# A change to a kernel

A Trainium2 kernel in raw Bass. Each change is traced through the code before it is run; then its result is given, and at the end why.

## The inputs

From the reference program:

~~~python
D_MODEL = 1024
BATCH = 1
SEQ = 256
DEPTH = 1
CHUNK = 64
N_META = 16
Q_BLOCK = 128
EPS = 1e-6
GLA_HEADS = 4
GLA_DK = 64
GLA_DV = 128
GLA_GATE_RANK = 16
GLA_TAU = 16.0
GLA_QK = GLA_HEADS * GLA_DK
GLA_VW = GLA_HEADS * GLA_DV
MLA_HEADS = 4
MLA_Q_RANK = 256
MLA_KV_RANK = 128
MLA_NOPE = 128
MLA_ROPE = 64
MLA_V = 128
MLA_OUT = MLA_HEADS * MLA_V
ROPE_BASE = 10000.0
D_MIX = GLA_VW + MLA_OUT
IN_WIDTHS = (GLA_QK, GLA_QK, GLA_VW, GLA_VW, GLA_GATE_RANK, MLA_Q_RANK, MLA_KV_RANK, MLA_ROPE)
D_IN = sum(IN_WIDTHS)
N_GROUPS = 8
EXPERTS_PER_GROUP = 8
N_EXPERTS = N_GROUPS * EXPERTS_PER_GROUP
TOP_K = 2
D_EXPERT = 512
MOE_BLOCK = 128
DEPTH_2 = 2
N_MEM = 256
N_MIXERS = 2
D_MIX_2 = D_MODEL
XA_HEADS = 4
XA_HEAD_DIM = D_MODEL // 16
D_XA = XA_HEADS * XA_HEAD_DIM
D_TOK = D_MIX_2 - D_XA
CONV_WIDTH = 3
ML_HEADS = 4
ML_HEAD_DIM = D_TOK // ML_HEADS
ML_CHUNK = 64
QK_CONV_WIDTH = 4
D_FF = 256 * int(math.ceil(8 * D_MODEL / 3 / 256))
LN_EPS = 1e-5
def setup_inputs(seed=0):
    out = dict(first_inputs(seed))
    for name, value in second_inputs(seed + 1).items():
        if name != "x":
            out[name + "_2"] = value
    return out
def setup_inputs(seed=0):
    import zlib
    import numpy as np
    out = dict(_drawn_inputs(seed))
    spreads = {}
    factors = {'gla_out_norm': 17.936,
     'mla_q_norm': 5.203,
     'mla_kv_norm': 6.314,
     'router_group_b': 33.719,
     'router_expert_b': 21.985,
     'head_norm_g_2': 29.938,
     'gla_b_a': 3.688,
     'ffn_norm': 7.242}
    for name, (base, spread) in spreads.items():
        noise = np.random.default_rng([zlib.crc32(name.encode()), seed]).standard_normal(out[name].shape)
        drawn = base * np.exp(spread * noise) if base else spread * noise
        out[name] = __import__('jax').numpy.asarray(drawn.astype(out[name].dtype))
    for name, factor in factors.items():
        out[name] = (out[name] * factor).astype(out[name].dtype)
    return out
~~~

## The kernel

This version passes the check below. Parts that the changes do not touch are left out, as marked.

~~~python
import numpy as np
from contextlib import ExitStack
import concourse.bass as bass
from concourse import mybir
F32 = mybir.dt.float32
I32 = mybir.dt.int32
ALU = mybir.AluOpType
ACT = mybir.ActivationFunctionType
AX = mybir.AxisListType
P = 128
D = 1024
KD = D // P
S = 256
TT = S // P
META = 16
# ... lines 16 to 21 left out
GH, DK, DV = 4, 64, 128
# ... lines 23 to 28 left out
NG, EG, NE, DE = 8, 8, 64, 512
SLOT = 32
FAR = 65536.0
QUAD = P // SLOT
# ... lines 33 to 36 left out
OVER_QUADS = -(-OVER_BLOCKS // QUAD)
OVER_AT = QUADS // 2
SLOTS = 8
XCHUNKS = 3 * NE
XH, XD = 4, 64
NM = 256
# ... lines 43 to 51 left out
        self.sem, self.n = sem, 0
# ... lines 53 to 65 left out
def mid(ap, n):
    return ap.unsqueeze(2).broadcast_to([ap.shape[0], ap.shape[1], n])
def rep(ap, n):
    return ap.unsqueeze(1).broadcast_to([ap.shape[0], n, ap.shape[1]])
# ... lines 70 to 73 left out
def expert_chunk(K, c):
    q, j = divmod(c, 3 * QUAD)
    if c >= XCHUNKS - QUAD:
        return K.dram["expert_w_down"][0, QUAD * q:QUAD * (q + 1)].rearrange("e (p k) n -> p e k n", p=P)[:, :, 2 * (j % 2):2 * (j % 2) + 2, 512 * (j % QUAD // 2):512 * (j % QUAD // 2 + 1)]
    return K.dram[("expert_w_gate", "expert_w_up", "expert_w_down")[j // QUAD]][0, QUAD * q + j % QUAD].rearrange("(p k) n -> p (k n)", p=P)
# ... lines 79 to 103 stand in the diff
            sem("f_a_" + n) for n in ("norm", "proj", "gla", "mla", "mem", "route"))
        self.v_u, self.v_ut, self.v_gla, self.v_mla, self.v_route = (sem("f_v_" + n) for n in ("u", "ut", "gla", "mla", "route"))
    def sync(self, sp):
        K, M, Y, ld, dram = self.K, self.M, self.Y, self.ld, self.dram
        w_in = dram["w_in"][0].rearrange("(k p) n -> p k n", p=P)
        wqb = dram["mla_w_qb"][0].rearrange("(k p) (h n) -> k p h n", p=P, h=MH)
        def params(dst, src):
            sp.dma_start(dst, src).then_inc(ld["params"], 16)
        for t in range(TT):
            sp.dma_start(K.h[:, t, :], dram["x"][0, t * P:(t + 1) * P, :]).then_inc(ld[f"x{t}"], 16)
        sp.dma_start(M.Wa[:, :, 0:ROPE], w_in[:, :, C_KR:C_KR + ROPE]).then_inc(ld["a"], 16)
        sp.dma_start(M.Wa[:, :, ROPE:ROPE + RANK], w_in[:, :, C_A:C_A + RANK]).then_inc(ld["a"], 16)
        sp.dma_start(M.Wlat[:, :, :], w_in[:, :, C_QL:C_QL + QR + KVR]).then_inc(ld["lat"], 16)
        sp.dma_start(M.Wk[:, :, :], w_in[:, :, C_K:C_K + GH * DK]).then_inc(ld["k"], 16)
        sp.dma_start(M.Wq[:, :, :], w_in[:, :, C_Q:C_Q + GH * DK]).then_inc(ld["q"], 16)
        sp.dma_start(M.Wv[:, :, :], w_in[:, :, C_V:C_V + GH * DV]).then_inc(ld["v"], 16)
# ... lines 120 to 124 left out
        for half in range(2):
            lo = half * ROPE
            for dst, src in ((slice(META, L), slice(0, S)), (slice(0, META), slice(S, L))):
                params(M.cos[lo:lo + ROPE, dst], dram["rope_cos"][:, src])
# ... lines 129 to 136 stand in the diff
        sp.wait_ge(self.turned, 4)
        sp.dma_start(Y.mem[:, :, :], dram["mem_2"][0].rearrange("(t p) d -> p t d", p=P)).then_inc(ld["mem"], 16)
        sp.dma_start(K.wout[:, :, :], dram["w_out"][0].rearrange("(k p) n -> p k n", p=P)).then_inc(ld["out"], 16)
        sp.wait_ge(self.proj, PROJ["r"])
# ... lines 141 to 161 stand in the diff
        us = M.uT[:, :, META:L]
        def group(o, lhs, rhs):
            for k in range(KD):
                i = pe.matmul(o, lhs(k), rhs(k), start=(k == 0), stop=(k == KD - 1))
            return i
        pe.wait_ge(self.made, 1)
# ... lines 168 to 181 left out
        pe.wait_ge(ld["a"], 32)
        pe.wait_ge(self.v_ut, 5)
        group(ps[0:ROPE + RANK, 5, 0:L], lambda k: M.Wa[:, k, :], lambda k: uS[:, k, :]).then_inc(self.proj, 1)
        pe.wait_ge(ld["lat"], 16)
        group(ps[:, 6, 0:L], lambda k: M.Wlat[:, k, QR:QR + KVR], lambda k: uS[:, k, :]).then_inc(self.proj, 1)
# ... lines 187 to 281 left out
        def scores(qt, bank, n):
            for hh in range(MH):
# ... lines 284 to 288 left out
                if hh % 2:
                    i.then_inc(self.mla, 1)
        pe.wait_ge(self.a_mem, 4)
        pe.wait_ge(self.made, 4)
        scores(0, lambda hh: (6 + hh // 2, (hh % 2) * S), META + P)
        pe.wait_ge(self.a_gla, A_GLA["att"])
        pe.wait_ge(self.a_gla, A_GLA["r"])
# ... lines 296 to 306 stand in the diff
        for t in range(TT):
            for hh in range(GH):
# ... lines 309 to 315 left out
        for qt in range(TT):
# ... lines 317 to 322 left out
            i.then_inc(self.mla, 1)
# ... lines 324 to 339 left out
        i.then_inc(self.mla, 1)
        pe.wait_ge(ld["out"], 16)
        pe.wait_ge(self.v_gla, V_GLA["y"])
# ... lines 343 to 387 stand in the diff
        elif q == 3:
            for k in range(KD):
                i = pe.matmul(ps[:, 7, 0:NM], Y.wk00[:, k, :], Y.memT[:, k, :], start=(k == 0), stop=(k == KD - 1))
# ... lines 391 to 395 left out
        i.then_inc(self.mem, 1)
    def blocks(self, pe):
        K, M, ps = self.K, self.M, self.ps
        pe.wait_ge(self.v_route, V_ROUTE["cmp"])
        pe.matmul(ps[0:1, 7, 0:OVER_QUADS * QUAD], K.ones[0:NE, 0:1], M.cmp[:, :], start=True, stop=True).then_inc(self.route, 1)
    def scalar(self, a):
        K, M, Y, ps, ld, dram = self.K, self.M, self.Y, self.ps, self.ld, self.dram
        def copy(dst, src, sem, **kw):
            a.activation(dst, src, ACT.Copy, **kw).then_inc(sem, 1)
        two = lambda b, n: ps[:, b:b + 2, 0:n]
        a.dma_start(M.hM[:, :], dram["meta_tokens"]).then_inc(ld["meta"], 16)
        a.dma_start(M.mixg[:, :], dram["mix_norm"][0].rearrange("(k p) -> p k", p=P), allow_slow_non_contiguous=True).then_inc(ld["meta"], 16)
        a.wait_ge(self.shown, 1)
# ... lines 409 to 411 left out
        for t in range(TT):
            a.wait_ge(ld[f"x{t}"], 16)
# ... lines 414 to 418 left out
        small = ((M.wa2[:, :], dram["gla_w_a2"][0]), (M.ba[:, :], dram["gla_b_a"][0].rearrange("(n p) -> p n", p=P)),
# ... lines 420 to 422 left out
        for dst, src in small:
# ... lines 424 to 465 left out
        for half in range(2):
# ... lines 467 to 491 left out
        a.wait_ge(self.mla, MLA["pt0"])
        a.wait_ge(self.made, 5)
        copy(M.pTa[:, :, 0:P], ps[:, 6, :].rearrange("p (h t) -> p h t", h=MH), self.a_mla)
        copy(M.pTm[0:META, :, 0:P], ps[0:META, 7, :].rearrange("p (h t) -> p h t", h=MH), self.a_mla)
        a.wait_ge(self.mla, MLA["pt1"])
# ... lines 497 to 503 left out
        for n in range(2):
            a.activation(M.rinv[:, 2 * n:2 * n + 2, :], M.rinv[:, 2 * n:2 * n + 2, :], ACT.Exp, scale=-0.5).then_inc(self.a_gla, 1)
# ... lines 506 to 512 stand in the diff
        for t in range(TT):
# ... lines 514 to 526 stand in the diff
        if q == 3:
            i = a.activation(K.memk[:, 0, 0, :], ps[:, 7, 0:NM], ACT.Copy)
        elif q == 1:
# ... lines 530 to 533 left out
    def vector(self, v):
        K, M, ps, ld = self.K, self.M, self.ps, self.ld
        c = lambda i: K.vc(v, i)
        G8 = lambda ap, n: ap.unsqueeze(2).broadcast_to([P, TT, n])
        natural = lambda t, b: ps[:, 2 * t + b, :].rearrange("p (k n) -> p k n", k=4)
# ... lines 539 to 542 left out
        v.memset(K.eps[:, 0:1], EPS).then_inc(self.shown, 1)
        for t in range(TT):
            v.wait_ge(self.a_norm, t + 1)
            c(v.reciprocal(M.rs[:, t:t + 1], M.rs[:, t:t + 1]))
            v.tensor_scalar(K.u[:, t, :], K.h[:, t, :], M.rs[:, t:t + 1], None, ALU.mult).then_inc(self.v_u, 1)
        v.wait_ge(self.a_norm, 3)
        c(v.reciprocal(M.rsM[:, :], M.rsM[:, :]))
        v.tensor_scalar(M.uM[:, :], M.hM[:, :], M.rsM[:, :], None, ALU.mult).then_inc(self.v_u, 1)
# ... lines 551 to 619 left out
        def highest(n, src):
            v.wait_ge(self.mla, MLA["s0"] + n)
# ... lines 622 to 637 left out
        v.wait_ge(self.masked, 3)
# ... lines 639 to 642 left out
        for n in range(2):
            v.wait_ge(self.a_gla, A_GLA["rinv"] + n)
# ... lines 645 to 669 stand in the diff
        def first_hot(out, val, top):
            c(v.tensor_tensor(M.tmp8[:, :, :], val, G8(top, EG), ALU.is_ge))
# ... lines 672 to 679 left out
        c(v.tensor_reduce(M.m1[:, :], M.sel[:, :, :], AX.X, ALU.max))
        first_hot(M.h1[:, :, :], M.sel[:, :, :], M.m1[:, :])
        c(v.scalar_tensor_tensor(out=M.sel[:, :, :], in0=M.h1[:, :, :], scalar=-BIG, in1=M.sel[:, :, :], op0=ALU.mult, op1=ALU.add))
# ... lines 683 to 693 stand in the diff
        c(v.tensor_tensor(M.t0[:, :], M.t0[:, :], M.gp[:, :], ALU.mult))
        c(v.reciprocal(K.gate[:, 0, :], M.t0[:, :]))
        c(v.tensor_tensor(K.gate[:, 1, :], K.gate[:, 0, :], M.ee[:, :], ALU.mult))
# ... lines 697 to 705 stand in the diff
    def marked(self, v, pos, slot):
        K, M = self.K, self.M
        at = [M.gtm[:, 0:2 * TT * NE // (RANKS - 1) + 1, :].rearrange("p e r -> p (e r)")[:, n * TT * NE:(n + 1) * TT * NE]
# ... lines 709 to 713 left out
            i = v.tensor_reduce(slot[:, n, :], at[n], AX.X, ALU.add)
        K.vc(v, i)
# ... lines 716 to 728 stand in the diff
        c(v.tensor_tensor(M.e64[0:NE, 0, :], M.ends[0:NE, :], K.ident[0:NE, 0:NE], ALU.mult))
        c(v.tensor_reduce(M.ecol[:, :], M.e64[0:NE, 0, :], AX.X, ALU.add))
        v.tensor_scalar(M.cmp[:, :], K.iota[0:NE, 0:OVER_QUADS * QUAD], M.ecol[:, 0:1], None, ALU.is_ge).then_inc(self.v_route, 1)
    def table(self, v):
        K, M, ps = self.K, self.M, self.ps
        v.wait_ge(self.route, ROUTE["be"])
        v.tensor_scalar(K.table[:, 0:OVER_QUADS * QUAD], ps[0:1, 7, 0:OVER_QUADS * QUAD], float(NE - 1), None, ALU.min).then_inc(self.v_route, 1)
    def gpsimd(self, g):
        K, M = self.K, self.M
        K.pc(g, g.memset(K.ident[:, :], 0.0))
        g.affine_select(out=K.ident[:, :], in_=K.ident[:, :], compare_op=ALU.not_equal, fill=1.0, base=0, pattern=[[-1, P]],
                        channel_multiplier=1).then_inc(self.made, 1)
        g.wait_ge(self.made, 1)
# ... lines 742 to 754 left out
        K.pc(g, g.affine_select(out=K.earlier[:, :], in_=K.ones[:, :], compare_op=ALU.is_gt, fill=0.0, base=0, pattern=[[1, P]],
                                channel_multiplier=-1))
# ... lines 757 to 790 left out
class Experts:
    def __init__(self, K, E, N, X, front):
        sem = K.sem
        self.front = front
        self.K, self.E, self.N, self.X, self.nc, self.ps = K, E, N, X, K.nc, K.ps
        self.spent = sem("e_spent")
# ... lines 797 to 802 left out
        self.half = [sem(f"e_half{n}") for n in range(QUAD)]
# ... lines 804 to 813 left out
    def sync(self, sp):
        K, E = self.K, self.E
        src = [K.dram["expert_w_" + kind][0].rearrange("e (p k) n -> e p (k n)", p=P) for kind in ("gate", "up", "down")]
        for c in range(SLOTS, XCHUNKS):
# ... lines 818 to 831 left out
            dst = E.W[:, c % SLOTS, :]
            if c < 2 * SLOTS:
                if c % QUAD == 0:
                    for x in range(2):
                        sp.wait_ge(self.early, 2 * QUAD * (c // QUAD - 2) + QUAD * (x + 1))
                        for n in range(c, c + QUAD):
                            sp.dma_start(E.W[:, n % SLOTS, x * D:(x + 1) * D], expert_chunk(K, n)[:, x * D:(x + 1) * D])\
                              .then_inc(E.arrived[n % SLOTS], 16)
                sp.wait_ge(self.spent, c - SLOTS + 1)
                sp.dma_start(dst[:, 2 * D:4 * D], expert_chunk(K, c)[:, 2 * D:4 * D]).then_inc(E.arrived[c % SLOTS], 16)
                continue
            if c < XCHUNKS - QUAD:
                if c % QUAD == 0:
                    sp.wait_ge(self.spent, c - SLOTS + QUAD)
                    sp.dma_start(E.W[:, c % SLOTS:c % SLOTS + QUAD, :], expert_four(K, c)).then_inc(E.arrived[c % SLOTS], 16)
            else:
                sp.wait_ge(self.spent, c - SLOTS + 1)
                dst = dst.rearrange("p (e k n) -> p e k n", e=QUAD, k=2)
                for k in range(2):
                    sp.dma_start(dst[:, :, k, :], expert_chunk(K, c)[:, :, k, :]).then_inc(self.half[c % QUAD] if k else E.arrived[c % SLOTS], 16)
    def tensor(self, pe):
        K, E, N, ps = self.K, self.E, self.N, self.ps
        def gather(sem=None):
# ... lines 855 to 860 left out
            return i
        def turn_mix():
# ... lines 863 to 869 stand in the diff
                for j in range(QUAD):
                    i = pe.matmul(ps[SLOT * j:SLOT * (j + 1), b, :], E.xT[:, x, k, SLOT * j:SLOT * (j + 1)],
# ... lines 872 to 877 stand in the diff
                for c in range(2):
                    for j in range(QUAD):
                        i = pe.matmul(ps[SLOT * j:SLOT * (j + 1), 2 + c, :], E.hT[:, f, SLOT * j:SLOT * (j + 1)],
                                      E.W[:, slot0 + j, f * D + c * 512:f * D + (c + 1) * 512], start=(f == 0), stop=(f == 3))
            return i
        def out_of_slice(c, m, f2):
            w = E.W[:, c % SLOTS, :].rearrange("p (e k n) -> p e k n", e=QUAD, k=2)
            for k in range(2):
                if k == 0:
                    pe.wait_ge(E.arrived[c % SLOTS], 16 * (c // SLOTS + 3) if c % QUAD == 0 else 80)
                else:
                    pe.wait_ge(self.half[c % QUAD], 16)
# ... lines 890 to 892 left out
            i.then_inc(self.spent, 1)
# ... lines 894 to 905 left out
        def pick(q):
            if q == 0:
                pe.wait_ge(self.front.a_route, 4)
            pe.wait_ge(self.select, q + 1)
            if q >= 2:
                pe.wait_ge(self.summed, TT * (q - 1))
# ... lines 912 to 917 stand in the diff
            pe.wait_ge(E.arrived[c % SLOTS], 16 * (c // SLOTS + 1 + 2 * (c >= SLOTS)))
        def wait_four(c):
            for n in range(QUAD if c < 2 * SLOTS else 1):
                wait_chunk(c + n)
        pick(0)
# ... lines 923 to 931 stand in the diff
                self.front.late_memory(pe, q)
            if q == 0:
                self.front.blocks(pe)
            if q == 4:
                pe.wait_ge(self.ld_ln, 80)
                pe.wait_ge(self.front.v_route, V_ROUTE["table"])
                pe.transpose(ps[:, 7, 0:104], N.lnr[:, :], K.ident[0:104, 0:104])
                pe.transpose(ps[:, 7, 104:170], N.cqr[:, :], K.ident[0:66, 0:66]).then_inc(self.ln_mm, 1)
            wait_four(at + QUAD)
            into(1, (at + QUAD) % SLOTS, q % 2, first=(q == 0)).then_inc(self.spent, QUAD)
# ... lines 942 to 944 left out
            if q < QUADS - 1:
                wait_four(at + 2 * QUAD)
                out_of((at + 2 * QUAD) % SLOTS).then_inc(self.spent, QUAD)
            else:
                pe.wait_ge(self.mix_out, QUADS)
# ... lines 950 to 986 left out
    def scalar(self, a):
        K, E, N, ps, dram = self.K, self.E, self.N, self.ps, self.K.dram
        def mix_copy(x):
            return a.activation(E.mixT[:, x, :, :], ps[:, 6, 0:TT * P].rearrange("p (t n) -> p t n", t=TT), ACT.Copy)
        def mix_out(q):
# ... lines 992 to 1035 left out
        K, E, N, ps = self.K, self.E, self.N, self.ps
# ... lines 1037 to 1049 left out
        K, E, N, ps = self.K, self.E, self.N, self.ps
# ... lines 1051 to 1133 left out
RING = 8
FPOS = 3 * NFC
AT_CONV = FPOS
AT_FFN = [0, FPOS + 14, 2 * FPOS + 14, 3 * FPOS + 31]
# ... lines 1138 to 1152 left out
def whole(K, M, E, N, X, Y, out):
    nc, ps, sem, dram, h = K.nc, K.ps, K.sem, K.dram, K.h
# ... lines 1155 to 1157 left out
    arrived = [sem(f"s_arrived{n}") for n in range(RING)]
# ... lines 1159 to 1162 left out
    front = Front(K, M, E, Y)
    moe = Experts(K, E, N, X, front)
    W = X.ring
# ... lines 1166 to 1174 left out
    E, QE = CW - 1, QW - 1
# ... lines 1176 to 1188 left out
    with nc.Block() as block:
# ... lines 1190 to 1227 left out
        def _(pe):
# ... lines 1229 to 1244 left out
            def ffn(n, j):
                at, t0, t1 = AT_FFN[n], slice(0, P), slice(P, S)
# ... lines 1247 to 1328 left out
            def group(i, bank):
                wait_chunk(pe, i)
                for f2 in range(2):
                    for k in range(KD):
                        mm = pe.matmul(ps[:, bank, f2 * S:(f2 + 1) * S], w8(i)[:, k, f2 * P:(f2 + 1) * P], N.xT[:, k, :],
                                       start=(k == 0), stop=(k == KD - 1))
                mm.then_inc(s["spent"], 1)
# ... lines 1336 to 1400 left out
                tile_group(at, 0, 1).then_inc(s["spent"], 1)
                tile_group(at + 1, 1, 1).then_inc(s["spent"], 1)
# ... lines 1403 to 1423 left out
            def lstm():
# ... lines 1425 to 1438 left out
                tile_group(at, 1, 1).then_inc(s["spent"], 1)
                tile_group(at + 1, 2, 1).then_inc(s["spent"], 1)
# ... lines 1441 to 1482 left out
                for st in range(TT):
                    for hh in range(HH):
                        A = PART[hh][0]
# ... lines 1486 to 1528 left out
        def _(a):
# ... lines 1530 to 1541 left out
            def spread(j, t):
                a.wait_ge(s["turned"], 4 * j + 2 * t + 2)
                for k in range(4):
                    src = ps[:, turned_at(j, t) + 1, k * P:(k + 1) * P]
                    dst = N.xT[:, 4 + k, t * P:(t + 1) * P]
                    if j:
                        i = a.activation(dst, src, ACT.Identity, scale=gT(j, 4 + k), bias=bT(j, 4 + k))
                    else:
                        i = a.activation(dst, src, ACT.Copy, scale=gT(j, 4 + k))
                i.then_inc(s["xt_a"], 1)
# ... lines 1552 to 1637 left out
        def _(v):
# ... lines 1639 to 1655 left out
            def spread(j, t):
                v.wait_ge(s["turned"], 4 * j + 2 * t + 1)
                for k in range(4):
                    src = ps[:, turned_at(j, t), k * P:(k + 1) * P]
                    dst = N.xT[:, k, t * P:(t + 1) * P]
                    if j:
                        i = v.tensor_scalar(dst, src, gT(j, k), bT(j, k), ALU.mult, ALU.add)
                    else:
                        i = v.tensor_scalar(dst, src, gT(j, k), None, ALU.mult)
                i.then_inc(s["xt_v"], 1)
# ... lines 1666 to 1683 left out
            def merged(n, j, scale, last):
                add = lambda t, m, x: K.vc.mark(v.scalar_tensor_tensor(out=h[:, t, m * 512:(m + 1) * 512], in0=x, scalar=scale,
# ... lines 1686 to 1747 left out
            def weight_sums(n, x):
# ... lines 1749 to 1757 left out
                if x < 2 * NFC:
                    o, w = o.rearrange("p j (k f) -> p j k f", k=4), w8(i)
                    a11, a12, a21, a22 = w[:, 0:4, 0:P], w[:, 4:8, 0:P], w[:, 0:4, P:FC], w[:, 4:8, P:FC]
                    first = K.vc.mark(v.tensor_tensor(o[:, 0], a21, a22, ALU.add))
# ... lines 1762 to 1765 left out
                else:
                    w = w2(i)
                    b11, b12, b21, b22 = w[:, 0, 0:512], w[:, 0, 512:D], w[:, 1, 0:512], w[:, 1, 512:D]
                    first = K.vc.mark(v.tensor_tensor(o[:, 0], b12, b11, ALU.subtract))
# ... lines 1770 to 1773 left out
            def token_sums(n, j):
# ... lines 1775 to 1777 left out
                first = K.vc.mark(v.tensor_tensor(N.xs[:, 0], b12, b11, ALU.subtract))
# ... lines 1779 to 1782 left out
            def ffn(n, j):
                at = AT_FFN[n]
                def post(cc):
# ... lines 1786 to 1796 left out
                    one = N.p1[:, cc % 2, :, :]
# ... lines 1798 to 1810 left out
                def hidden_sums(cc):
# ... lines 1812 to 1815 left out
                    first = K.vc.mark(v.tensor_tensor(o[:, 0], x[:, 1], x[:, 3], ALU.add))
# ... lines 1817 to 2015 left out
def place(nc, into, prefix, at, end, **shapes):
    for name, (shape, dt) in shapes.items():
        into.tiles[name] = nc.alloc_sbuf_tensor_at(prefix + name, list(shape), dt, offset=at)
        at += -(-int(np.prod(shape[1:])) * 4 // 32) * 32
        assert at <= end, (name, at - end)
    return at
def f(*shape):
    return (shape, F32)
def network(nc, dram, out):
    K = Kit()
    K.nc, K.dram = nc, dram
    with ExitStack() as ctx:
        K.sem = lambda name: ctx.enter_context(nc.semaphore(name))
        K.vc, K.ac, K.pc = Chain(K.sem("v_chain")), Chain(K.sem("a_chain")), Chain(K.sem("p_chain"))
        K.ps = ctx.enter_context(nc.psum_tensor("banks", [P, 8, 512], F32))
# ... lines 2031 to 2037 left out
        at = place(nc, K, "c_", c1, end, memv=f(P, 2, TT, XH * XD))
        N, E, M, X, Y = Kit(), Kit(), Kit(), Kit(), Kit()
        at = place(nc, N, "n_", at, end, lnT=f(P, 170), stats=f(P, TT, 2, 6), mv=f(P, TT, 2), root=f(P, TT), ss=f(P, 2, TT), warm=f(P, 1))
        at = place(nc, K, "k_", at, end, gate=f(P, 2, TT), slot=f(P, 2, TT), slotq=f(P, QUADS, 2 * TT),
                   table=((1, OVER_QUADS * QUAD + 1), I32))
        work = place(nc, E, "e_", at, end, fng=f(P, KD))
        A = end - SLOTS * 16384
        T = [A + n * 16384 for n in range(SLOTS)]
        place(nc, E, "e_", A, end, W=f(P, SLOTS, 4 * D))
        place(nc, X, "x_", A, T[4], ring=f(P, RING, KD * FC))
        low = place(nc, K, "k_", work, A, u=f(P, TT, D))
        E.arrived = [K.sem(f"e_arrived{n}") for n in range(SLOTS)]
        M.fng = E.fng
# ... lines 2051 to 2055 left out
        place(nc, M, "p_", T[6], end, hM=f(META, D), uM=f(META, D), uT=f(P, KD, L), qT=f(P, 2, S), kT=f(P, 2, L), gx=f(P, 2, L), ge=f(P, 2, L),
              gl=f(P, 2, L), gb=f(P, 2, L), keep=f(P, 2, L))
        place(nc, M, "q_", T[0], T[1], kn=f(P, MH, L), qn=f(P, MH, S), vv=f(P, TT, MH * MV))
# ... lines 2059 to 2065 stand in the diff
        place(nc, M, "p_", c1, c1 + 4096, sqkv=f(P, L), krS=f(ROPE, L), rt=f(ROPE, L))
        w0 = place(nc, M, "w_", low, A, v=f(P, TT, GH * DV), qz=f(P, 2, 2, S))
        w1 = place(nc, M, "w_", w0, A, wqn=f(P, 2, MH, NOPE))
        w2 = place(nc, M, "w_", w1, A, vM=f(P, GH * DV), kem=f(P, 2, 4, 2 * META))
        w3 = place(nc, M, "w_", w2, A, wqr=f(P, 2, MH, ROPE), wqs=f(P, 2, MH, ROPE), wkvb=f(P, 1024), cos=f(P, L), sin=f(P, L), qlT=f(P, 2, S),
                   kvT=f(P, L))
        k0 = low + 35 * 1024 + 512
        place(nc, M, "w_", k0 - 2624, k0, wr=f(P, KD, NG + NE), br=f(P, NG + NE))
# ... lines 2074 to 2082 stand in the diff
        place(nc, M, "p_", k0, w4, rk=f(P, L), rq=f(P, S))
        place(nc, M, "q_", k0, w4, junk2=f(P, D))
        place(nc, M, "p_", w5, A, rtq=f(P, 2, S), rtc=f(P, 2, S))
        place(nc, M, "q_", w2, w3, qr=f(ROPE + 1, MH, S))
        n0 = place(nc, E, "e_", low, A, one=f(P, 4, TT, P), pick=f(P, TT, P), mix=f(P, TT, P), mixT=f(P, 2, TT, P))
        n1 = place(nc, E, "e_", n0, A, act=f(P, DE), hid=f(P, DE), xT=f(P, 2, KD, P), hT=f(P, 4, P))
        place(nc, E, "e_", n0, n1, y=f(P, D))
        late = w5 - 12288
# ... lines 2091 to 2097 stand in the diff
        place(nc, N, "n_", A - 4096, A, g=f(P, D))
        n1 = place(nc, X, "x_", low, A, b=f(P, D))
        place(nc, X, "x_", work, low, xT=f(P, KD, S))
# ... lines 2101 to 2120 left out
def rotary_tables():
    pos = np.concatenate([META + np.arange(S), np.arange(META)]).astype(np.float32)
# ... lines 2123 to 2126 left out
def kernel(**inputs):
# ... lines 2128 to 2132 left out
    dram = {name: nc.dram_tensor("in_" + name, a.shape, mybir.dt.from_np(a.dtype), kind="ExternalInput").ap()
# ... lines 2134 to 2138 left out
~~~

## The check

Each version is built for the chip and then run in the instruction-level simulator with its race detector on. The run must end, and the outputs must be finite and agree with the reference within bounds. A version can fail by a data race, a semaphore race, a deadlock, NaN or inf, wrong values, a read of memory that it has not written, or a refusal by the build. The simulator fills memory that was never written with NaN and refuses most reads of bytes that still belong to an earlier tile.

## Change 1, to the kernel above

~~~diff
--- before.py
+++ after.py
@@ -79,25 +79,25 @@
 def counts(*names):
     return {name: n + 1 for n, name in enumerate(names)}
 SCALE = float(NOPE + ROPE) ** -0.5
-N_PARAMS = 22
+N_PARAMS = 23
 WARM = 12
 PROJ = counts("a", "kv", "ql", "gate", "k0", "okv", "oql", "k1", "q", "v0", "v1", "vm", "r0", "r")
 GLA = counts("ket", "att0", "att", "u0", "u1", "u2", "u3", "o", "on0", "on1")
 MLA = counts("kn0", "kn1", "rope", "qn", "vv", "vvm", "s0", "s1", "s2", "s3", "pt0", "pt1", "o")
-ROUTE = counts("h0", "t0", "h1", "t1", "logits", "rank", "be")
+ROUTE = counts("half", "h0", "h1a", "t0", "h1", "t1a", "l0", "t1", "logits", "rank", "total", "be")
 A_PROJ = counts("al", "kr", "sqkv", "sqql", "k0", "k1", "q", "v0", "v1", "vm")
 A_GLA = counts("ln", "eb", "enb", "dec", "ket0", "ket1", "kem", "att0", "att", "r0", "r", "sq0", "sq", "rinv", "rinv1")
 A_MLA = counts("rk", "rq", "kn0", "kn1", "qn", "vv", "vvm", "p0", "p1", "p2", "p3", "p4", "p5", "p6", "p7", "pta0", "pt0", "pta1", "ptb",
                "pt", "y")
 V_GLA = counts("x", "na", "b", "ke", "st0", "st1", "st2", "st3", "or0", "or1", "y0", "y")
 V_MLA = counts("ql", "qr", "m0", "m1", "m2", "m3", "p0", "p1")
-V_ROUTE = counts("h0", "ut0", "h1", "ut1", "rs", "gexp", "dexp", "hot", "cmp", "table")
+V_ROUTE = counts("h0", "h1a", "ut0", "h1", "ut1a", "ut1", "rs", "gexp", "dexp", "hot", "cmp", "table")
 class Front:
     def __init__(self, K, M, E, Y):
         self.K, self.M, self.E, self.Y, self.nc, self.ps, self.dram = K, M, E, Y, K.nc, K.ps, K.dram
         sem = K.sem
-        self.ld = {n: sem("f_ld_" + n) for n in ("x0", "x1", "meta", "small", "params", "a", "lat", "k", "q", "v", "r", "out", "mem", "kv")}
-        self.made, self.shown, self.masked = sem("f_made"), sem("f_shown"), sem("f_masked")
+        self.ld = {n: sem("f_ld_" + n) for n in ("x0", "x1", "meta", "small", "params", "a", "lat", "k", "q", "v", "r", "out", "mem", "kv", "late")}
+        self.made, self.shown, self.masked, self.mem_out = sem("f_made"), sem("f_shown"), sem("f_masked"), sem("f_mem_out")
         self.turned, self.proj, self.gla, self.mla, self.mem, self.route = (
             sem("f_" + n) for n in ("turned", "proj", "gla", "mla", "mem", "route"))
         self.a_norm, self.a_proj, self.a_gla, self.a_mla, self.a_mem, self.a_route = (
@@ -129,8 +129,9 @@
                 params(M.sin[lo:lo + HR, dst], dram["rope_sin"][HR:ROPE, src])
                 params(M.sin[lo + HR:lo + ROPE, dst], dram["rope_sin"][0:HR, src])
         sp.dma_start(M.Wr[:, :, :], w_in[:, :, C_R:C_R + GH * DV]).then_inc(ld["r"], 16)
-        params(M.wr[:, :, 0:NG], dram["router_group_w"][0].rearrange("(p k) n -> p k n", k=KD))
-        params(M.wr[:, :, NG:NG + NE], dram["router_expert_w"][0].rearrange("(p k) n -> p k n", k=KD))
+        params(M.wr[:, :, 0:NG], dram["router_group_w"][0].rearrange("(k p) n -> p k n", p=P))
+        params(M.wr[:, :, NG:NG + NE], dram["router_expert_w"][0].rearrange("(k p) n -> p k n", p=P))
+        sp.dma_start(M.fngk[:, :], dram["ffn_norm"][0].rearrange("(k p) -> p k", p=P), allow_slow_non_contiguous=True).then_inc(ld["params"], 16)
         params(M.br[:, 0:NG], dram["router_group_b"][0].partition_broadcast(P))
         params(M.br[:, NG:NG + NE], dram["router_expert_b"][0].partition_broadcast(P))
         params(M.fng[:, :], dram["ffn_norm"][0].rearrange("(p k) -> p k", k=KD))
@@ -141,21 +142,24 @@
         sp.wait_ge(self.v_gla, V_GLA["ke"])
         sp.wait_ge(self.a_gla, A_GLA["dec"])
         wkv = [dram["w_kv_mem_2"][l].rearrange("(k p) n -> p k n", p=P) for l in range(2)]
-        sp.dma_start(Y.wkv0[:, :, :], wkv[0][:, :, P:512]).then_inc(ld["kv"], 16)
-        sp.dma_start(Y.wk00[:, :, :], wkv[0][:, :, 0:P]).then_inc(ld["kv"], 16)
-        sp.dma_start(Y.wk10[:, :, :], wkv[1][:, :, 0:P]).then_inc(ld["kv"], 16)
-        for c in (0, 1, 2, 3, 4, 5, 7, 6):
+        sp.dma_start(Y.wv0[:, :, :], wkv[0][:, :, 256:512]).then_inc(ld["kv"], 16)
+        for c in (6, 0, 1, 2, 3, 4, 5, 7):
             if c == 0:
+                sp.wait_ge(self.mla, MLA["s3"])
+                sp.dma_start(Y.wk01[:, :, :], wkv[0][:, :, P:256]).then_inc(ld["kv"], 16)
                 sp.wait_ge(self.mla, MLA["o"])
             if c == 4:
+                sp.wait_ge(self.route, ROUTE["half"])
+            if c == 5:
                 sp.wait_ge(self.route, ROUTE["h1"])
-            if c == 6:
-                sp.wait_ge(self.a_route, 4)
-                sp.wait_ge(self.v_route, V_ROUTE["gexp"])
-                sp.dma_start(Y.wk11[:, :, :], wkv[1][:, :, P:256]).then_inc(ld["kv"], 16)
-                sp.dma_start(Y.wv1[:, :, :], wkv[1][:, :, 256:512]).then_inc(ld["kv"], 16)
-                sp.wait_ge(self.mem, 5)
             sp.dma_start(self.E.W[:, c, :], expert_chunk(K, c)).then_inc(self.E.arrived[c], 16)
+        sp.wait_ge(self.a_route, 4)
+        sp.wait_ge(self.v_route, V_ROUTE["gexp"])
+        sp.dma_start(Y.wk11[:, :, :], wkv[1][:, :, P:256]).then_inc(ld["late"], 16)
+        sp.dma_start(Y.wv1[:, :, :], wkv[1][:, :, 256:512]).then_inc(ld["late"], 16)
+        sp.wait_ge(self.mem, 5)
+        sp.dma_start(Y.wk00[:, :, :], wkv[0][:, :, 0:P]).then_inc(ld["late"], 16)
+        sp.dma_start(Y.wk10[:, :, :], wkv[1][:, :, 0:P]).then_inc(ld["late"], 16)
     def tensor(self, pe):
         K, M, Y, ps, ld = self.K, self.M, self.Y, self.ps, self.ld
         uS = M.uT
@@ -296,11 +300,11 @@
         scores(1, lambda hh: ((1, 2, 4, 5)[hh], 0), L)
         def keys(half):
             for k in range(4 * half, 4 * half + 4):
-                i = pe.matmul(ps[:, 0, NM:2 * NM], Y.wkv0[:, k, 0:P], Y.memT[:, k, :], start=(k == 0), stop=(k == KD - 1))
+                i = pe.matmul(ps[:, 0, NM:2 * NM], Y.wk01[:, k, :], Y.memT[:, k, :], start=(k == 0), stop=(k == KD - 1))
             if half:
                 i.then_inc(self.mem, 1)
         def values(x):
-            group(ps[:, 1, x * 256:(x + 1) * 256], lambda k: Y.memT[:, k, x * P:(x + 1) * P], lambda k: Y.wkv0[:, k, P:384])\
+            group(ps[:, 1, x * 256:(x + 1) * 256], lambda k: Y.memT[:, k, x * P:(x + 1) * P], lambda k: Y.wv0[:, k, :])\
                 .then_inc(self.mem, 1)
         pe.wait_ge(self.masked, 2)
         pe.wait_ge(self.v_gla, V_GLA["st3"])
@@ -343,45 +347,57 @@
         for t in range(TT):
             for n in range(2):
                 for k in range(4):
-                    pe.matmul(ps[:, 4 + 2 * t + n, :], M.yT[:, k, t * P:(t + 1) * P], K.wout[:, k, n * 512:(n + 1) * 512],
-                              start=(k == 0), stop=False)
+                    i = pe.matmul(ps[:, 4 + 2 * t + n, :], M.yT[:, k, t * P:(t + 1) * P], K.wout[:, k, n * 512:(n + 1) * 512],
+                                  start=(k == 0), stop=False)
+        i.then_inc(self.route, 1)
         pe.wait_ge(self.a_mla, A_MLA["y"])
-        def turn_rows(t):
-            pe.wait_ge(self.v_route, V_ROUTE["h0"] + 2 * t)
-            for k in range(KD):
-                i = pe.transpose(ps[:, 4 + 2 * t + k // 4, (k % 4) * P:(k % 4 + 1) * P], K.h[:, t, k::KD], K.ident[:, :])
-            i.then_inc(self.route, 1)
-        for t in range(TT):
-            for n in range(2):
-                for k in range(4, KD):
-                    i = pe.matmul(ps[:, 4 + 2 * t + n, :], M.yT[:, k, t * P:(t + 1) * P], K.wout[:, k, n * 512:(n + 1) * 512],
-                                  start=False, stop=(k == KD - 1))
-                if (t, n) == (1, 0):
-                    turn_rows(0)
-            i.then_inc(self.route, 1)
-        def logits(t):
-            pe.wait_ge(self.v_route, V_ROUTE["ut0"] + 2 * t)
-            for k in range(KD):
+        def project(t, n):
+            for k in range(4, KD):
+                i = pe.matmul(ps[:, 4 + 2 * t + n, :], M.yT[:, k, t * P:(t + 1) * P], K.wout[:, k, n * 512:(n + 1) * 512],
+                              start=False, stop=(k == KD - 1))
+            return i
+        def turn_rows(t, n):
+            for j in range(4):
+                i = pe.transpose(ps[:, 4 + 2 * t + n, j * P:(j + 1) * P], K.h[:, t, (4 * n + j) * P:(4 * n + j + 1) * P], K.ident[:, :])
+            return i
+        def logits(t, n):
+            for k in range(4 * n, 4 * n + 4):
                 i = pe.matmul(ps[:, 4 + 2 * t, 0:NG + NE], M.rT[:, k, t * P:(t + 1) * P], M.wr[:, k, :], start=(k == 0), stop=(k == KD - 1))
             return i
-        pe.wait_ge(ld["kv"], 48)
-        logits(0)
-        turn_rows(1)
+        project(0, 0)
+        project(0, 1).then_inc(self.route, 1)
+        project(1, 0).then_inc(self.route, 1)
+        pe.wait_ge(self.v_route, V_ROUTE["h0"])
+        turn_rows(0, 0)
+        turn_rows(0, 1).then_inc(self.route, 1)
+        project(1, 1).then_inc(self.route, 1)
+        pe.wait_ge(self.v_route, V_ROUTE["h1a"])
+        turn_rows(1, 0).then_inc(self.route, 1)
+        pe.wait_ge(self.v_route, V_ROUTE["ut0"])
+        logits(0, 0)
+        logits(0, 1).then_inc(self.route, 1)
+        pe.wait_ge(self.v_route, V_ROUTE["h1"])
+        turn_rows(1, 1).then_inc(self.route, 1)
+        pe.wait_ge(self.v_route, V_ROUTE["ut1a"])
+        logits(1, 0)
+        pe.wait_ge(self.v_route, V_ROUTE["ut1"])
+        logits(1, 1).then_inc(self.route, 1)
+        pe.wait_ge(ld["kv"], 32)
         keys(0)
-        logits(1).then_inc(self.route, 1)
         keys(1)
         values(0)
         pe.wait_ge(self.v_route, V_ROUTE["hot"])
         pe.matmul(ps[:, 5, 0:NE], K.earlier[:, :], M.hot[:, 0, :], start=True, stop=True)
         pe.matmul(ps[:, 5, NE:2 * NE], K.earlier[:, :], M.hot[:, 1, :], start=True, stop=False)
-        pe.matmul(ps[:, 5, NE:2 * NE], K.ones[:, :], M.hot[:, 0, :], start=False, stop=True)
-        pe.matmul(ps[:, 5, 2 * NE:3 * NE], K.ones[:, :], M.hot[:, 0, :], start=True, stop=False)
-        pe.matmul(ps[:, 5, 2 * NE:3 * NE], K.ones[:, :], M.hot[:, 1, :], start=False, stop=True).then_inc(self.route, 1)
+        i = pe.matmul(ps[:, 5, NE:2 * NE], K.ones[:, :], M.hot[:, 0, :], start=False, stop=True)
+        i.then_inc(self.route, 1)
+        pe.matmul(ps[:, 2, 0:NE], K.ones[:, :], M.hot[:, 0, :], start=True, stop=False)
+        pe.matmul(ps[:, 2, 0:NE], K.ones[:, :], M.hot[:, 1, :], start=False, stop=True).then_inc(self.route, 1)
         values(1)
     def late_memory(self, pe, q):
         Y, ps = self.Y, self.ps
         if q == 1:
-            pe.wait_ge(self.ld["kv"], 80)
+            pe.wait_ge(self.ld["late"], 64)
             for x, w in enumerate((Y.wk10, Y.wk11)):
                 for k in range(KD):
                     i = pe.matmul(ps[:, 7, x * NM:(x + 1) * NM], w[:, k, :], Y.memT[:, k, :], start=(k == 0), stop=(k == KD - 1))
@@ -506,7 +522,7 @@
         a.wait_ge(self.mla, MLA["o"])
         copy(M.yT[:, 4:8, :], ps[:, 1:3, :].rearrange("p b (h t) -> p (b h) t", h=2), self.a_mla)
         for t in range(TT):
-            a.wait_ge(self.v_route, V_ROUTE["h0"] + 2 * t)
+            a.wait_ge(self.v_route, V_ROUTE["h1" if t else "h0"])
             K.ac(a, a.activation(M.junk2[:, :], K.h[:, t, :], ACT.Square, scale=D ** -0.5, accum_out=M.ss[:, t:t + 1]))
             root(M.rs[:, t:t + 1], M.ss[:, t:t + 1], P).then_inc(self.a_route, 1)
         a.wait_ge(self.v_route, V_ROUTE["rs"])
@@ -514,13 +530,13 @@
             a.activation(K.u[:, t, :].rearrange("p (k n) -> p k n", k=KD), K.h[:, t, :].rearrange("p (n k) -> p k n", k=KD), ACT.Copy,
                          scale=M.rs[:, t:t + 1]).then_inc(self.a_route, 1)
         a.wait_ge(self.mem, 3)
-        a.activation(K.memk[:, 0, 1, :], ps[:, 0, NM:2 * NM], ACT.Copy)
+        a.activation(K.memk[:, 0, 1, :], ps[:, 0, NM:2 * NM], ACT.Copy).then_inc(self.mem_out, 1)
         a.wait_ge(self.v_route, V_ROUTE["gexp"])
         a.activation(M.ge8[:, :, :], M.ge8[:, :, :], ACT.Exp).then_inc(self.a_route, 1)
         a.wait_ge(self.v_route, V_ROUTE["dexp"])
         a.activation(M.ee[:, :], M.ee[:, :], ACT.Exp).then_inc(self.a_route, 1)
         a.wait_ge(self.mem, 5)
-        a.activation(K.memv[:, 0, :, :], ps[:, 1, :].rearrange("p (t n) -> p t n", t=TT), ACT.Copy)
+        a.activation(K.memv[:, 0, :, :], ps[:, 1, :].rearrange("p (t n) -> p t n", t=TT), ACT.Copy).then_inc(self.mem_out, 1)
     def late_memory_out(self, a, q):
         K, ps = self.K, self.ps
         a.wait_ge(self.mem, 5 + q)
@@ -645,25 +661,36 @@
             v.wait_ge(self.v_gla, V_GLA["or0"] + n)
             v.tensor_tensor(M.yT[:, 2 * n:2 * n + 2, :], M.yT[:, 2 * n:2 * n + 2, :], M.rinv[:, 2 * n:2 * n + 2, :],
                             ALU.mult).then_inc(self.v_gla, 1)
-        for t in range(TT):
-            v.wait_ge(self.route, ROUTE["h0"] + 2 * t)
-            v.tensor_tensor(K.h[:, t, :], K.h[:, t, :], ps[:, 4 + 2 * t:6 + 2 * t, :].rearrange("p b n -> p (b n)"),
-                            ALU.add).then_inc(self.v_route, 1)
-            v.wait_ge(self.route, ROUTE["t0"] + 2 * t)
-            for b in range(2):
-                i = v.tensor_tensor(M.rT[:, 4 * b:4 * b + 4, t * P:(t + 1) * P],
-                                    ps[:, 4 + 2 * t + b, :].rearrange("p (k n) -> p k n", k=4),
-                                    mid(M.fng[:, 4 * b:4 * b + 4], P), ALU.mult)
-            i.then_inc(self.v_route, 1)
+        def turned_row(t, n):
+            return v.tensor_tensor(M.rT[:, 4 * n:4 * n + 4, t * P:(t + 1) * P], natural(2 + t, n), mid(M.fngk[:, 4 * n:4 * n + 4], P), ALU.mult)
+        def half(t, n):
+            x = K.h[:, t, n * 512:(n + 1) * 512]
+            return v.tensor_tensor(x, x, ps[:, 4 + 2 * t + n, :], ALU.add)
+        def logit(t):
+            return v.scalar_tensor_tensor(out=M.lg[:, t, :], in0=ps[:, 4 + 2 * t, 0:NG + NE], scalar=M.rs[:, t:t + 1], in1=M.br[:, :],
+                                          op0=ALU.mult, op1=ALU.add)
+        v.wait_ge(self.route, ROUTE["h0"])
+        half(0, 0)
+        half(0, 1).then_inc(self.v_route, 1)
+        v.wait_ge(self.route, ROUTE["h1a"])
+        half(1, 0).then_inc(self.v_route, 1)
+        v.wait_ge(self.route, ROUTE["t0"])
+        turned_row(0, 0)
+        turned_row(0, 1).then_inc(self.v_route, 1)
+        v.wait_ge(self.route, ROUTE["h1"])
+        half(1, 1).then_inc(self.v_route, 1)
+        v.wait_ge(self.route, ROUTE["t1a"])
+        turned_row(1, 0).then_inc(self.v_route, 1)
+        v.wait_ge(self.route, ROUTE["t1"])
+        turned_row(1, 1).then_inc(self.v_route, 1)
         v.wait_ge(self.a_route, 2)
         v.reciprocal(M.rs[:, :], M.rs[:, :]).then_inc(self.v_route, 1)
         v.wait_ge(self.v_route, V_ROUTE["rs"])
         v.wait_ge(self.masked, 4)
+        v.wait_ge(self.route, ROUTE["l0"])
+        logit(0)
         v.wait_ge(self.route, ROUTE["logits"])
-        for t in range(TT):
-            i = v.scalar_tensor_tensor(out=M.lg[:, t, :], in0=ps[:, 4 + 2 * t, 0:NG + NE], scalar=M.rs[:, t:t + 1], in1=M.br[:, :],
-                                       op0=ALU.mult, op1=ALU.add)
-        c(i)
+        c(logit(1))
         gl = M.lg[:, :, 0:NG]
         c(v.tensor_reduce(M.t0[:, :], gl, AX.X, ALU.max))
         v.tensor_tensor(M.ge8[:, :, :], gl, G8(M.t0[:, :], NG), ALU.subtract).then_inc(self.v_route, 1)
@@ -683,11 +710,15 @@
         c(v.tensor_reduce(M.m2[:, :], M.sel[:, :, :], AX.X, ALU.max))
         v.tensor_tensor(M.ee[:, :], M.m2[:, :], M.m1[:, :], ALU.subtract).then_inc(self.v_route, 1)
         first_hot(M.h2[:, :, :], M.sel[:, :, :], M.m2[:, :])
+        def spread(dst, one, t):
+            return v.tensor_tensor(dst[:, t, :].rearrange("p (g e) -> p g e", g=NG), mid(M.gh[:, t, :], EG), rep(one[:, t, :], NG), ALU.mult)
+        c(v.tensor_tensor(M.sel[:, :, :], M.h1[:, :, :], M.h2[:, :, :], ALU.add))
+        spread(M.hot, M.sel, 0)
+        spread(M.hot, M.sel, 1).then_inc(self.v_route, 1)
         for t in range(TT):
             for dst, one in ((M.x1, M.h1), (M.x2, M.h2)):
-                i = v.tensor_tensor(dst[:, t, :].rearrange("p (g e) -> p g e", g=NG), mid(M.gh[:, t, :], EG), rep(one[:, t, :], NG), ALU.mult)
+                i = spread(dst, one, t)
         c(i)
-        v.tensor_tensor(M.hot[:, :, :], M.x1[:, :, :], M.x2[:, :, :], ALU.add).then_inc(self.v_route, 1)
         v.wait_ge(self.a_route, 6)
         c(v.tensor_reduce(M.gp[:, :], M.ge8[:, :, :], AX.X, ALU.add))
         c(v.tensor_scalar(M.t0[:, :], M.ee[:, :], 1.0, None, ALU.add))
@@ -697,9 +728,9 @@
         v.wait_ge(self.route, ROUTE["rank"])
         rank = ps[:, 5, 0:2 * NE].rearrange("p (t e) -> p t e", t=TT)
         v.tensor_tensor(M.pos[:, :, :], rank, rep(M.e32[:, :], TT), ALU.add)
-        v.tensor_scalar(M.hot[:, :, :], rank, float(SLOT), FAR, ALU.is_ge, ALU.mult)
-        c(v.tensor_copy(M.cnt[:, :], ps[:, 5, 2 * NE:3 * NE]))
-        c(v.tensor_tensor(M.e64[:, :, :], M.pos[:, :, :], M.hot[:, :, :], ALU.add))
+        i = v.tensor_scalar(M.far[:, :, :], rank, float(SLOT), FAR, ALU.is_ge, ALU.mult)
+        c(i)
+        c(v.tensor_tensor(M.e64[:, :, :], M.pos[:, :, :], M.far[:, :, :], ALU.add))
         self.marked(v, M.e64, M.first)
         c(v.tensor_tensor(K.slotq[:, :, :], rep(M.first[:, :, :].rearrange("p n t -> p (n t)"), QUADS), mid(K.iotaq[:, :], 2 * TT),
                           ALU.subtract))
@@ -716,13 +747,15 @@
     def bounds(self, v):
         K, M, ps = self.K, self.M, self.ps
         c = lambda i: K.vc(v, i)
+        v.wait_ge(self.route, ROUTE["total"])
+        c(v.tensor_copy(M.cnt[:, :], ps[:, 2, 0:NE]))
         c(v.tensor_tensor(M.gtm[:, :, :], mid(M.cnt[:, :], RANKS - 1), rep(M.i32[:, 1:RANKS], NE), ALU.is_gt))
         c(v.tensor_reduce(M.nb[:, :], M.gtm[:, :, :], AX.X, ALU.add))
         c(v.tensor_tensor_scan(M.ends[:, :], K.ones[:, 0:NE], M.nb[:, :], 0.0, ALU.mult, ALU.add))
         c(v.tensor_tensor(M.nb[:, :], M.ends[:, :], M.nb[:, :], ALU.subtract))
         v.tensor_copy(K.table[:, OVER_QUADS * QUAD:OVER_QUADS * QUAD + 1], M.ends[0:1, NE - 1:NE])
         c(v.scalar_tensor_tensor(out=M.nb[:, :], in0=M.nb[:, :], scalar=float(SLOT), in1=M.off[:, :], op0=ALU.mult, op1=ALU.add))
-        c(v.scalar_tensor_tensor(out=M.e64[:, :, :], in0=M.hot[:, :, :], scalar=1.0 / FAR, in1=rep(M.nb[:, :], TT), op0=ALU.mult, op1=ALU.mult))
+        c(v.scalar_tensor_tensor(out=M.e64[:, :, :], in0=M.far[:, :, :], scalar=1.0 / FAR, in1=rep(M.nb[:, :], TT), op0=ALU.mult, op1=ALU.mult))
         c(v.tensor_tensor(M.pos[:, :, :], M.pos[:, :, :], M.e64[:, :, :], ALU.add))
         self.marked(v, M.pos, K.slot)
         c(v.tensor_scalar(K.slot[:, :, :], K.slot[:, :, :], float(-NE * SLOT), None, ALU.add))
@@ -863,7 +896,7 @@
             for t in range(TT):
                 i = pe.transpose(ps[:, 6, t * P:(t + 1) * P], E.mix[:, t, :], K.ident[:, :])
             return i
-        def into(b, slot0, x, ready=None, first=False):
+        def into(b, slot0, x, ready=None, first=False, within=None):
             for k in range(KD):
                 if ready and k % 4 == 0:
                     pe.wait_ge(self.x_out, ready + k // 4)
@@ -872,6 +905,8 @@
                                   E.W[:, slot0 + j, k * DE:(k + 1) * DE], start=(k == 0), stop=(k == KD - 1))
                 if first and k in (1, KD // 2 - 1):
                     i.then_inc(self.early, QUAD)
+                if within and k == 1:
+                    within()
             return i
         def out_of(slot0):
             for f in range(4):
@@ -912,6 +947,8 @@
             gather(self.x_mm)
             if q:
                 pe.wait_ge(self.mix_out, q)
+                mixing(q)
+        def mixing(q):
             pe.wait_ge(self.mixed, q + 1)
             turn_mix().then_inc(self.mix_mm, 1)
         def wait_chunk(c):
@@ -923,9 +960,9 @@
         for q in range(QUADS):
             at = 3 * QUAD * q
             if q == 0:
-                pe.wait_ge(self.mix_out, 1)
+                pe.wait_ge(self.front.mem_out, 2)
             wait_four(at)
-            into(0, at % SLOTS, q % 2, 2 * q + 1, first=(q == 0)).then_inc(self.spent, QUAD)
+            into(0, at % SLOTS, q % 2, 2 * q + 1, first=(q == 0), within=(lambda: mixing(0)) if q == 0 else None).then_inc(self.spent, QUAD)
             if q < QUADS - 1:
                 pick(q + 1)
             if q in (1, 2, 3):
@@ -2059,7 +2096,6 @@
         place(nc, M, "q_", T[1], T[2], sc=f(P, TT * MH, L), ke_t=f(P, TT, 2, S), kem_t=f(P, S), vvM=f(P, MH * MV))
         place(nc, M, "q_", T[2], T[3], pTa=f(P, MH, S), pTb=f(P, MH, P), pTm=f(P, MH, S), att=f(P, TT, GH, P))
         place(nc, M, "q_", T[7], end, sq=f(P, GH, S), rinv=f(P, GH, S), yT=f(P, KD, S))
-        place(nc, Y, "y_", T[6], T[7], wkv0=f(P, KD, 384))
         place(nc, Y, "y_", work, low, mem=f(P, TT, D))
         place(nc, M, "q_", work, low, st=f(P, NCH, 2, DV))
         place(nc, M, "p_", c0, c1, junk=f(P, D))
@@ -2074,9 +2110,11 @@
         place(nc, M, "p_", w3, k0 - 2624, sqql=f(P, 2, S), alT=f(RANK, L))
         w4 = place(nc, M, "w_", k0, A, ke=f(P, 2, L), krz=f(ROPE + 1, 2, L))
         w5 = place(nc, M, "w_", w4, A, wa2=f(RANK, GH * DK), inv128=f(P, P), inv256=f(P, P),
-                   mixg=f(P, KD), ba=f(P, 2), gg=f(P, GH), qg=f(P, 2), kvg=f(P, 1), ss=f(P, TT), rs=f(P, TT), ssM=f(META, 1), rsM=f(META, 1),
+                   mixg=f(P, KD), fngk=f(P, KD), ba=f(P, 2), gg=f(P, GH), qg=f(P, 2), kvg=f(P, 1), ss=f(P, TT), rs=f(P, TT), ssM=f(META, 1), rsM=f(META, 1),
                    dec=f(P, 2, NCH + 1), mx=f(P, TT * MH), rsum=f(P, TT * MH), warm=f(P, 1))
         place(nc, Y, "y_", w5, A, memT=f(P, KD, NM))
+        place(nc, Y, "y_", w5 - 20480, w5 - 12288, wv0=f(P, KD, 256))
+        place(nc, Y, "y_", low + 12288, low + 16384, wk01=f(P, KD, P))
         place(nc, Y, "y_", w5 - 20480, w5, wk00=f(P, KD, P), wk10=f(P, KD, P), wk11=f(P, KD, P), wv1=f(P, KD, 256))
         place(nc, M, "q_", low, w0, rT=f(P, KD, S))
         place(nc, M, "q_", w0, w1, rg=f(P, GH, S))
@@ -2091,7 +2129,7 @@
         place(nc, M, "r_", n0, n0 + 2048, lg=f(P, TT, NG + NE), t0=f(P, TT), t1=f(P, TT), ge8=f(P, TT, NG), tmp8=f(P, TT, EG), gh=f(P, TT, NG),
               gp=f(P, TT), sel=f(P, TT, EG), m1=f(P, TT), m2=f(P, TT), h1=f(P, TT, EG), h2=f(P, TT, EG), ee=f(P, TT))
         place(nc, M, "r_", n0 + 2048, n0 + 4096, cnt=f(P, NE), nb=f(P, NE), ends=f(P, NE), first=f(P, 2, TT))
-        place(nc, M, "r_", n0 + 8192, late - 8192, e64=f(P, TT, NE), x1=f(P, TT, NE), x2=f(P, TT, NE), hot=f(P, TT, NE),
+        place(nc, M, "r_", n0 + 8192, late - 8192, e64=f(P, TT, NE), x1=f(P, TT, NE), x2=f(P, TT, NE), hot=f(P, TT, NE), far=f(P, TT, NE),
               gtm=f(P, NE, RANKS - 1), i8=f(P, TT, EG), i8i=((P, TT, EG), I32), i32=f(P, RANKS), i32i=((P, RANKS), I32), e32i=((P, NE), I32),
               ecol=f(NE, 1), cmp=f(NE, OVER_QUADS * QUAD), pos=f(P, TT, NE), e32=f(P, NE), off=f(P, NE))
         place(nc, N, "n_", w5 - 12288, w5, lnr=f(104, P), cqr=f(66, P))
~~~

### Trace

1. Hunks in order.
- Counts: N_PARAMS 22→23; ROUTE has 12 names, V_ROUTE 12; new semaphores `late` and `mem_out`.
- Sync params: `M.wr` becomes "(k p) n"; new DMA into `M.fngk`.
- Sync weights: `Y.wv0`, `Y.wk01`; chunk order 6,0,1,2,3,4,5,7; `late` takes four DMAs.
- Tensor: keys and values read `wk01`/`wv0`; projections, transposes and logits are interleaved over banks 4 to 7; the total moves to bank 2; new waits.
- Scalar: t=1 waits `h1`; two `mem_out` increments.
- Vector: halves of h, `turned_row`, `logit`, `spread`, `M.far`; cnt is read from bank 2 in `bounds`.
- Experts: `into` takes `within`; q=0 waits `mem_out` 2; `mixing(0)` moves inside `into`.
- Places: `wkv0` removed; `fngk`, `wv0`, `wk01`, `far` added.

2. Do the ROUTE increments match the names? On PE: i after the k<4 loops =1 (half), project(0,1)=2 (h0), project(1,0)=3 (h1a), turn_rows(0,1)=4 (t0), project(1,1)=5 (h1), turn_rows(1,0)=6 (t1a), logits(0,1)=7 (l0), turn_rows(1,1)=8 (t1), logits(1,1)=9, rank 10, total 11, blocks 12 (be). All twelve agree.

3. V_ROUTE: half(0,1)=1, half(1,0)=2 (h1a), turned_row(0,1)=3 (ut0), half(1,1)=4 (h1), turned_row(1,0)=5, turned_row(1,1)=6, rs 7, gexp 8, dexp 9, hot 10, cmp 11, table 12. Alternating the two queues: PE reaches `h0` having posted route 3; Vector needs 2, then 3; PE posts 4 and 5; Vector passes 3 and 4; PE waits 2, 3, 4, 5, 6, each already reachable. There is no cycle.

4. Bank sharing, t=0: half(0,0) and half(0,1) read banks 4 and 5, and turn_rows(0,*) writes them after v_route 1. PE then writes bank 7 while Vector reads 6, 4 and 5. turn_rows(1,0) writes bank 6 after v_route 2. logits(0) writes bank 4 after v_route 3. turn_rows(1,1) writes bank 7 after 4. logits(1,0) writes bank 6 after 5, which is posted by the reader of bank 6. The Vector queue is strict FIFO, so a later increment covers the unposted half. Only one accumulation group is open per bank.

5. Does the feature order still match? The transpose takes columns (4n+j)·128 into bank 4+2t+n. `natural(2 + t, n)` is bank 2(2+t)+n, the same. `fngk[p,k]` = ffn_norm[128k+p], and wr row is 128k+p. The sum is the same contraction. `K.u` still uses the (p k) `fng`. Each product is [P,4,128] with one PSUM input, which is legal.

6. Addresses from `low`, with L=272: w0=8192, w1=12288, w2=15360, w3=28864, k0=36352, w4=40704. The w5 block is 2048 + ten 32-byte tiles + dec (64 if NCH is 4) + 96 = 2528, so w5=43232, 32 above before. `wv0` is 22752 to 30944. It covers the tail of wkvb, cos, sin, qlT, kvT, sqql and the first 32 bytes of alT (30912). Before, `wk00` and `wk10` were loaded there under the same waits, up to 30912. The new piece is alT, the gate input; PROJ gate is 4 and the load follows `PROJ["r"]`=14. That closes it. The gap between w5 and A cannot be formed.

7. `wk01` is 12288 to 16384: over vM, kem, the start of wqr, and the first 1024 bytes of `qr` (15360 to 19456). Could scores still read qr? Sync waits `MLA["s3"]`, the fourth scores increment. Could kem and vM be read later? `st3` is awaited just after scores(1) with no matmul printed between, so the u groups that feed it were issued earlier, and matmuls complete in order. Later tenant: E.xT[:,0] is exactly 12288 to 16384, written after the gather, which follows keys on PE. The r_ tiles lie at 8192 to 12288 and from 16384, either side.

8. Chunk 6 fills T[6] after proj r, ke and dec. Tenants are hM, uM and uT (8192 to 16896). uT feeds projections, the last of which is r; its tail past 12288 is newly overwritten this early, and proj 14 covers it. Lines 2051 to 2055 are left out. Chunk 4 goes after `half`, chunk 5 after h1: this fits a `wout` of 32768 bytes starting at T[4], with k 0 to 3 in T[4]. That placement is not printed. Chunk 7 over yT follows h1, the last projection.

9. DMA counts: kv = wv0+wk01 = 32, waited in full. late = four DMAs = 64, in full. Params gained one DMA and the constant one. wk11/wv1 cover fngk, br, rs and wr; they wait a_route 4 and v_route 8, past turned_row (6), both logits and the u copies. wk00/wk10 cover wv0 and wait mem 5, posted by values(1). No wait in that tail needs a later sync instruction.

10. Routing: hot = gh·(h1+h2), the same 0/1 mask as x1+x2. sel is overwritten after first_hot read it, and chained before spread. ge8 and ee are separate. `far` replaces the overwriting of hot, which PE may still read for the total; both readers of the flag, e64 and bounds, were renamed.

11. Space for `far`: n0+8192=16384 up to late−8192=22752, 6368 bytes. RANKS is not printed; from 256 tokens over 32 it would be 8. Five 512-byte tiles 2560, gtm 1792, i8 and i8i 128, i32 pair 64, e32i 256, ecol 32, cmp about 64, pos 512, e32 and off 512: 5920. It fits. The shifted tiles end at 22336, inside the old wkvb and below wv0, also inside E.hT (20480 to 22528). hT is filled after the second `into`, which follows `blocks` waiting cmp, the end of bounds.

12. Bank 2: the previous reader is the scalar yT copy of banks 1 and 2; PE passed `A_MLA["y"]`. Vector reads it after `total`. The next printed writer is out_of, fed by hT, hence after cmp. The gather's banks are left out.

13. q=0: `into(0)` writes bank 0. Formerly mix_out 1 proved the memk read finished. Now mem_out reaches 2 only after memk (bank 0) and memv (bank 1), posted in order by one engine. memv waits mem 5 and dexp, both posted without Experts, so no loop.

14. mixing(0) runs at k=1, writing bank 6 while bank 0's group stays open: a separate bank, whose last reader was logit(1). Could x_out 1 depend on mix_mm 1? If `x_out` 1 were posted only after the mixT copy, PE would stall at k=0. The lines that post `x_out` are left out, so this stays open.

15. Weighing: counts, banks, overlays and layout all close on printed lines. The riskiest new access is `wk01` over `qr`, closed by `sp.wait_ge(self.mla, MLA["s3"])`. What remains is the unseen order of x_out against mix_mm, and the unseen room below A. The forecast is a pass.

Verdict before the run: it passes the check (chance of passing: 80 in 100).

### Result

The version passed the check. It also gave the right result on a Trainium2 chip.

## Why change 1 passed

A near version failed with a semaphore race:

~~~text
SemaphoreRace: SP (I-302) increments semaphore 189:f_ld_kv from 32 to 48 and is not ordered after PE (I-1314)'s wait for it >= 32, which can be met by SP (I-286) (incremented it to 16), SP (I-289) (incremented it to 32) and also by SP (I-289) (incremented it to 32) and this update: on hardware the wait may pass after either.
~~~

From that version to this one (the hunks that bear on the fault; 3 others are left out):

~~~diff
--- before.py
+++ after.py
@@ -97,5 +97,5 @@
         self.K, self.M, self.E, self.Y, self.nc, self.ps, self.dram = K, M, E, Y, K.nc, K.ps, K.dram
         sem = K.sem
-        self.ld = {n: sem("f_ld_" + n) for n in ("x0", "x1", "meta", "small", "params", "a", "lat", "k", "q", "v", "r", "out", "mem", "kv")}
+        self.ld = {n: sem("f_ld_" + n) for n in ("x0", "x1", "meta", "small", "params", "a", "lat", "k", "q", "v", "r", "out", "mem", "kv", "late")}
         self.made, self.shown, self.masked, self.mem_out = sem("f_made"), sem("f_shown"), sem("f_masked"), sem("f_mem_out")
         self.turned, self.proj, self.gla, self.mla, self.mem, self.route = (
@@ -156,9 +156,9 @@
         sp.wait_ge(self.a_route, 4)
         sp.wait_ge(self.v_route, V_ROUTE["gexp"])
-        sp.dma_start(Y.wk11[:, :, :], wkv[1][:, :, P:256]).then_inc(ld["kv"], 16)
-        sp.dma_start(Y.wv1[:, :, :], wkv[1][:, :, 256:512]).then_inc(ld["kv"], 16)
+        sp.dma_start(Y.wk11[:, :, :], wkv[1][:, :, P:256]).then_inc(ld["late"], 16)
+        sp.dma_start(Y.wv1[:, :, :], wkv[1][:, :, 256:512]).then_inc(ld["late"], 16)
         sp.wait_ge(self.mem, 5)
-        sp.dma_start(Y.wk00[:, :, :], wkv[0][:, :, 0:P]).then_inc(ld["kv"], 16)
-        sp.dma_start(Y.wk10[:, :, :], wkv[1][:, :, 0:P]).then_inc(ld["kv"], 16)
+        sp.dma_start(Y.wk00[:, :, :], wkv[0][:, :, 0:P]).then_inc(ld["late"], 16)
+        sp.dma_start(Y.wk10[:, :, :], wkv[1][:, :, 0:P]).then_inc(ld["late"], 16)
     def tensor(self, pe):
         K, M, Y, ps, ld = self.K, self.M, self.Y, self.ps, self.ld
@@ -398,5 +398,5 @@
         Y, ps = self.Y, self.ps
         if q == 1:
-            pe.wait_ge(self.ld["kv"], 96)
+            pe.wait_ge(self.ld["late"], 64)
             for x, w in enumerate((Y.wk10, Y.wk11)):
                 for k in range(KD):
~~~

The easiest break is `pe.wait_ge(ld["kv"], 32)`. It now stands after `logits(1, 1)`, so `V_ROUTE["gexp"]` no longer proves that PE has passed it: Vector can reach that count once `logits(1, 1)` has posted, with PE still at the wait. Before the change `pe.wait_ge(ld["kv"], 48)` preceded `logits(0)`, so the later loads were ordered behind it through the logits.

In the near version the loads of `Y.wk11`, `Y.wv1`, `Y.wk00` and `Y.wk10` all incremented `kv`. The message names the first step past the count: SP (I-302), 32 to 48, not ordered after PE (I-1314)'s wait for 32. By position it is likely the `Y.wk11` load. PE could take part of the count from it and read `wv0` or `wk01` before they had fully landed.

Here `kv` gets only the `wv0` and `wk01` loads, 2 × 16 = 32, exactly the awaited value. The four later loads go to `late`, 4 × 16 = 64, awaited in full by `late_memory`. The deciding rule comes from the message, a wait that different increments can meet. The Trainium skill's DMA page gives the chip's side: DMAs in flight on one semaphore can fill each other's count, since each engine posts its own +1. The chip run here was right; no chip run of the near version is shown.

The trace in hindsight. The forecast was right. Step 9 decided it: `kv` 32 and `late` 64, each "waited in full", recount correctly. It did not ask whether `gexp` still orders the later loads behind PE's `kv` wait or behind the two loads which that wait counts; it does neither, which is the fault that the second semaphore cures here. Step 11 is false in "The shifted tiles end at 22336": 16384 + 5920 = 22304. Step 14 is false in "so the xT[1] gather is ordered after it as before": `pick` issues `gather(self.x_mm)` before `pe.wait_ge(self.mix_out, q)`, and the earlier wait for `mix_out` 1, which stood before `into(0)`, is gone. Step 15 is false in "all close on printed lines", as the unprinted values named next show. Step 11 also rested on unprinted `RANKS` and `OVER_QUADS`, step 8 on the unprinted placement of `wout`, step 6 on `NCH` being 4. The run's end settles step 14's doubt about a stall between `x_out` and `mix_mm`, and the build settles the room below `A`.

To carry over. When a wait on a shared DMA semaphore moves later on its engine, check that every increment beyond the awaited count is still ordered after that wait or after the increments which the wait counts, or that the awaited value equals all the increments the semaphore ever receives.
